# Small carrier instructions after two waits of the mixture-of-experts stage: a Pool memset in the pass loop and a ScalarE copy after it, into a new two-column SBUF tile

A Trainium2 kernel in raw Bass, reviewed for correctness before it was run.

## The reference

~~~python
import math
import jax, jax.numpy as jnp
from jax import lax
import numpy as np
D_MODEL = 1024
BATCH = 1
SEQ = 512
DEPTH = 2
DEC_BATCH = 8
DEC_SEQ = 16
PAST_LEN = 256
CHUNK = 64
HEAD_DIM = 64
N_MLSTM_HEADS = 4
N_ATT_HEADS = 8
N_POOL_GROUPS = 4
POOL_GROUP_DIM = 64
POOL_WINDOWS = (2, 4, 8, 16)
POOL_HIST = 15
D_MLSTM = N_MLSTM_HEADS * HEAD_DIM
D_ATT = N_ATT_HEADS * HEAD_DIM
D_POOL = N_POOL_GROUPS * POOL_GROUP_DIM
D_MIX = D_MLSTM + D_ATT + D_POOL
N_IDX_HEADS = 4
D_IDX = 64
TOPK_MAX = 256
IDX_QBLK = 32
N_BUCKETS = 32
MAX_DISTANCE = 128
D_FF = 2816
N_EXPERTS = 8
TOP_K = 2
D_FF_EXPERT = 1408
N_DENSE = (DEPTH + 1) // 2
N_MOE = DEPTH // 2
D_IN = 4 * D_MLSTM + 2 * N_MLSTM_HEADS + 3 * D_ATT + N_IDX_HEADS * D_IDX + D_IDX + N_IDX_HEADS + D_POOL
FORGET_BIAS = 3.0
EPS = 1e-6
kernel_name = 'hybrid_streaming_mlstm_dsa_pool_step'
def _split_points():
    sizes = (D_MLSTM, D_MLSTM, D_MLSTM, D_MLSTM, N_MLSTM_HEADS, N_MLSTM_HEADS,
             D_ATT, D_ATT, D_ATT, N_IDX_HEADS * D_IDX, D_IDX, N_IDX_HEADS, D_POOL)
    return [int(s) for s in np.cumsum(sizes)[:-1]]
def _rmsnorm(x, g):
    xf = x.astype(jnp.float32)
    y = xf * lax.rsqrt(jnp.mean(xf * xf, axis=-1, keepdims=True) + EPS)
    return (y * g.astype(jnp.float32)).astype(x.dtype)
def _rel_bucket(rel):
    nb = N_BUCKETS // 2
    max_exact = nb // 2
    ret = jnp.where(rel > 0, nb, 0)
    n = jnp.abs(rel)
    nf = jnp.maximum(n, 1).astype(jnp.float32)
    large = max_exact + (jnp.log(nf / max_exact) / math.log(MAX_DISTANCE / max_exact)
                         * (nb - max_exact)).astype(jnp.int32)
    large = jnp.minimum(large, nb - 1)
    return ret + jnp.where(n < max_exact, n, large)
def _mlstm_chunk(carry, inp):
    c_mat, n_vec, m_sc = carry
    q, k, v, ig, lf = inp
    L = q.shape[2]
    b = jnp.cumsum(lf, axis=-1)
    causal = jnp.tril(jnp.ones((L, L), dtype=bool))
    d_log = jnp.where(causal, b[..., :, None] - b[..., None, :] + ig[..., None, :], -jnp.inf)
    g_log = b + m_sc[..., None]
    m_tok = jnp.maximum(g_log, jnp.max(d_log, axis=-1))
    w_intra = jnp.exp(d_log - m_tok[..., None]) * jnp.einsum('bhjd,bhsd->bhjs', q, k)
    inter = jnp.exp(g_log - m_tok)
    num = (inter[..., None] * jnp.einsum('bhvk,bhjk->bhjv', c_mat, q)
           + jnp.einsum('bhjs,bhsv->bhjv', w_intra, v))
    den = inter * jnp.einsum('bhk,bhjk->bhj', n_vec, q) + jnp.sum(w_intra, axis=-1)
    h = num / jnp.maximum(jnp.abs(den), jnp.exp(-m_tok))[..., None]
    m_new = m_tok[..., -1]
    w_state = jnp.exp(b[..., -1:] - b + ig - m_new[..., None])
    decay = jnp.exp(b[..., -1] + m_sc - m_new)
    c_new = decay[..., None, None] * c_mat + jnp.einsum('bhs,bhsv,bhsk->bhvk', w_state, v, k)
    n_new = decay[..., None] * n_vec + jnp.einsum('bhs,bhsk->bhk', w_state, k)
    return (c_new, n_new, m_new), h
def _dsa_block(q, q_idx, w_idx, q_pos, k, v, k_idx, k_pos, rel_bias, n_sel):
    f32 = jnp.float32
    dots = jnp.einsum('bqjd,bsd->bqjs', q_idx, k_idx).astype(f32) * D_IDX ** -0.5
    score = jnp.einsum('bqj,bqjs->bqs', w_idx.astype(f32), jax.nn.relu(dots))
    admissible = (k_pos[None, :] // CHUNK) <= (q_pos[:, None] // CHUNK)
    score = jnp.where(admissible[None], score, -jnp.inf)
    _, sel = lax.top_k(score, n_sel)
    sel_pos = k_pos[sel]
    ok = (sel_pos // CHUNK) <= (q_pos[None, :, None] // CHUNK)
    gather = jax.vmap(lambda kb, ib: kb[ib])
    k_sel = gather(k, sel)
    v_sel = gather(v, sel)
    logits = jnp.einsum('bqhd,bqkhd->bhqk', q, k_sel).astype(f32) * HEAD_DIM ** -0.5
    bias = rel_bias[_rel_bucket(sel_pos - q_pos[None, :, None])]
    logits = logits + jnp.moveaxis(bias, -1, 1).astype(f32)
    logits = jnp.where(ok[:, None], logits, -jnp.inf)
    probs = jax.nn.softmax(logits, axis=-1).astype(v.dtype)
    return jnp.einsum('bhqk,bqkhd->bqhd', probs, v_sel)
def _pool_mix(u, hist, w_pool_l, scale_l):
    f32 = jnp.float32
    B, T, _ = u.shape
    if hist is None:
        prefix = jnp.zeros((B, POOL_HIST, D_POOL), u.dtype)
        n_hist = 0
    else:
        prefix = hist.astype(u.dtype)
        n_hist = POOL_HIST
    u_ext = jnp.concatenate([prefix, u], axis=1)
    cs = jnp.cumsum(u_ext.astype(f32), axis=1)
    cs = jnp.concatenate([jnp.zeros((B, 1, D_POOL), f32), cs], axis=1)
    t = jnp.arange(T)
    groups = []
    for g, w in enumerate(POOL_WINDOWS):
        sl = slice(g * POOL_GROUP_DIM, (g + 1) * POOL_GROUP_DIM)
        win_sum = cs[:, POOL_HIST + 1:, sl] - cs[:, POOL_HIST + 1 - w:POOL_HIST + 1 - w + T, sl]
        count = jnp.minimum(t + 1 + n_hist, w).astype(f32)
        groups.append(win_sum / count[None, :, None] - u[..., sl].astype(f32))
    pooled = jnp.stack(groups, axis=2)
    mixed = jnp.einsum('btgc,gcd->btgd', pooled, w_pool_l.astype(f32)).reshape(B, T, D_POOL)
    mixed = mixed * scale_l.astype(f32)
    return mixed.astype(u.dtype), u_ext[:, -POOL_HIST:]
def _token_mixers(h, l, hist, p):
    f32 = jnp.float32
    B, T, _ = h.shape
    z = h @ p['w_in'][l]
    mq, mk, mv, mo, mi, mf, aq, ak, av, iq, ik, iw, pu = jnp.split(z, _split_points(), axis=-1)
    def heads(t):
        return t.reshape(B, T, N_MLSTM_HEADS, HEAD_DIM).transpose(0, 2, 1, 3).astype(f32)
    q_m = heads(mq)
    k_m = heads(mk) * HEAD_DIM ** -0.5
    v_m = heads(mv)
    b_g = p['b_gates'][l].astype(f32)
    ig = (mi.astype(f32) + b_g[:N_MLSTM_HEADS]).transpose(0, 2, 1)
    lf = jax.nn.log_sigmoid(mf.astype(f32) + b_g[N_MLSTM_HEADS:]).transpose(0, 2, 1)
    if hist is None:
        nc = T // CHUNK
        def chunks(t):
            return jnp.moveaxis(t.reshape(t.shape[:2] + (nc, CHUNK) + t.shape[3:]), 2, 0)
        init = (jnp.zeros((B, N_MLSTM_HEADS, HEAD_DIM, HEAD_DIM), f32),
                jnp.zeros((B, N_MLSTM_HEADS, HEAD_DIM), f32),
                jnp.zeros((B, N_MLSTM_HEADS), f32))
        (c_new, n_new, m_new), hs = lax.scan(
            _mlstm_chunk, init, (chunks(q_m), chunks(k_m), chunks(v_m), chunks(ig), chunks(lf)))
        hs = jnp.moveaxis(hs, 0, 2).reshape(B, N_MLSTM_HEADS, T, HEAD_DIM)
    else:
        init = (hist[3].astype(f32), hist[4].astype(f32), hist[5].astype(f32))
        (c_new, n_new, m_new), hs = _mlstm_chunk(init, (q_m, k_m, v_m, ig, lf))
    h_mlstm = jax.nn.sigmoid(mo.astype(f32)) * hs.transpose(0, 2, 1, 3).reshape(B, T, D_MLSTM)
    q_a = aq.reshape(B, T, N_ATT_HEADS, HEAD_DIM)
    k_a = ak.reshape(B, T, N_ATT_HEADS, HEAD_DIM)
    v_a = av.reshape(B, T, N_ATT_HEADS, HEAD_DIM)
    q_i = iq.reshape(B, T, N_IDX_HEADS, D_IDX)
    if hist is None:
        n_sel = min(TOPK_MAX, T // 4)
        pos = jnp.arange(T)
        nb = T // IDX_QBLK
        def blocks(t):
            return jnp.moveaxis(t.reshape((B, nb, IDX_QBLK) + t.shape[2:]), 1, 0)
        def one_block(args):
            qb, qib, wb, pb = args
            return _dsa_block(qb, qib, wb, pb, k_a, v_a, ik, pos, p['rel_bias'], n_sel)
        att = lax.map(one_block, (blocks(q_a), blocks(q_i), blocks(iw), pos.reshape(nb, IDX_QBLK)))
        att = jnp.moveaxis(att, 0, 1).reshape(B, T, D_ATT)
    else:
        past = hist[0].shape[1]
        k_all = jnp.concatenate([hist[0].astype(k_a.dtype), k_a], axis=1)
        v_all = jnp.concatenate([hist[1].astype(v_a.dtype), v_a], axis=1)
        kidx_all = jnp.concatenate([hist[2].astype(ik.dtype), ik], axis=1)
        n_sel = min(TOPK_MAX, (past + T) // 4)
        att = _dsa_block(q_a, q_i, iw, past + jnp.arange(T), k_all, v_all, kidx_all,
                         jnp.arange(past + T), p['rel_bias'], n_sel).reshape(B, T, D_ATT)
    h_pool, pool_new = _pool_mix(pu, None if hist is None else hist[6],
                                 p['w_pool'][l], p['pool_scale'][l])
    mix = jnp.concatenate([h_mlstm.astype(h.dtype), att.astype(h.dtype), h_pool], axis=-1)
    out = mix @ p['w_out'][l]
    return out, (k_a, v_a, ik, c_new, n_new, m_new, pool_new)
def _swiglu(x, wa, wb, wc):
    return (jax.nn.silu(x @ wa) * (x @ wb)) @ wc
def _moe(h, w_router, b_router, we1, we3, we2):
    f32 = jnp.float32
    B, T, D = h.shape
    x = h.reshape(B * T, D)
    logits = (x @ w_router).astype(f32) + b_router.astype(f32)
    top_v, top_i = lax.top_k(logits, TOP_K)
    gates = jax.nn.softmax(top_v, axis=-1)
    comb = jnp.sum(jax.nn.one_hot(top_i, N_EXPERTS, dtype=f32) * gates[..., None], axis=1)
    y = jnp.zeros(x.shape, f32)
    for e in range(N_EXPERTS):
        y = y + comb[:, e:e + 1] * _swiglu(x, we1[e], we3[e], we2[e]).astype(f32)
    return y.astype(h.dtype).reshape(B, T, D)
def _layer(x, c, l, hist, p):
    B = x.shape[0]
    mod = (jax.nn.silu(c) @ p['w_ada'][l] + p['b_ada'][l]).reshape(B, 6, D_MODEL)
    sh1, sc1, g1, sh2, sc2, g2 = [mod[:, i, None, :] for i in range(6)]
    h = _rmsnorm(x, p['norm_g'][l, 0]) * (1 + sc1) + sh1
    mix, st = _token_mixers(h, l, hist, p)
    x = x + g1 * mix
    h = _rmsnorm(x, p['norm_g'][l, 1]) * (1 + sc2) + sh2
    j = l // 2
    if l % 2 == 0:
        ffn = _swiglu(h, p['w1'][j], p['w3'][j], p['w2'][j])
    else:
        ffn = _moe(h, p['w_router'][j], p['b_router'][j], p['we1'][j], p['we3'][j], p['we2'][j])
    x = x + g2 * ffn
    return x, st
def _trunk(x, c, hists, p):
    states = []
    for l in range(DEPTH):
        hist = None if hists is None else tuple(s[l] for s in hists)
        x, st = _layer(x, c, l, hist, p)
        states.append(st)
    y = _rmsnorm(x, p['final_g'])
    stacked = [jnp.stack([st[i] for st in states], axis=0) for i in range(7)]
    return y, stacked
def setup_inputs(seed: int = 0) -> dict:
    key = jax.random.key(seed)
    keys = list(jax.random.split(key, 40))
    counter = [0]
    def nrm(shape, scale=1.0):
        k = keys[counter[0]]
        counter[0] += 1
        return jax.random.normal(k, shape, jnp.float32) * scale
    D = D_MODEL
    inputs = {
        'x_prompt': nrm((BATCH, SEQ, D)),
        'x_sample': nrm((DEC_BATCH, DEC_SEQ, D)),
        'c_prompt': nrm((BATCH, D)),
        'c_sample': nrm((DEC_BATCH, D)),
        'cache_k': nrm((DEPTH, DEC_BATCH, PAST_LEN, N_ATT_HEADS, HEAD_DIM)),
        'cache_v': nrm((DEPTH, DEC_BATCH, PAST_LEN, N_ATT_HEADS, HEAD_DIM)),
        'cache_kidx': nrm((DEPTH, DEC_BATCH, PAST_LEN, D_IDX)),
        'state_C': nrm((DEPTH, DEC_BATCH, N_MLSTM_HEADS, HEAD_DIM, HEAD_DIM), 0.5),
        'state_n': nrm((DEPTH, DEC_BATCH, N_MLSTM_HEADS, HEAD_DIM)),
        'state_m': nrm((DEPTH, DEC_BATCH, N_MLSTM_HEADS)),
        'state_pool': nrm((DEPTH, DEC_BATCH, POOL_HIST, D_POOL)),
        'rel_bias': nrm((N_BUCKETS, N_ATT_HEADS), 0.5),
        'norm_g': 1.0 + nrm((DEPTH, 2, D), 0.02),
        'w_ada': nrm((DEPTH, D, 6 * D), 0.5 * D ** -0.5),
        'b_ada': nrm((DEPTH, 6 * D), 0.02),
        'w_in': nrm((DEPTH, D, D_IN), D ** -0.5),
        'b_gates': jnp.concatenate([nrm((DEPTH, N_MLSTM_HEADS), 0.1),
                                    FORGET_BIAS + nrm((DEPTH, N_MLSTM_HEADS), 0.1)], axis=-1),
        'w_pool': nrm((DEPTH, N_POOL_GROUPS, POOL_GROUP_DIM, POOL_GROUP_DIM), POOL_GROUP_DIM ** -0.5),
        'pool_scale': 1.0 + nrm((DEPTH, D_POOL), 0.02),
        'w_out': nrm((DEPTH, D_MIX, D), D_MIX ** -0.5),
        'w1': nrm((N_DENSE, D, D_FF), D ** -0.5),
        'w3': nrm((N_DENSE, D, D_FF), D ** -0.5),
        'w2': nrm((N_DENSE, D_FF, D), D_FF ** -0.5),
        'w_router': nrm((N_MOE, D, N_EXPERTS), D ** -0.5),
        'b_router': nrm((N_MOE, N_EXPERTS), 0.01),
        'we1': nrm((N_MOE, N_EXPERTS, D, D_FF_EXPERT), D ** -0.5),
        'we3': nrm((N_MOE, N_EXPERTS, D, D_FF_EXPERT), D ** -0.5),
        'we2': nrm((N_MOE, N_EXPERTS, D_FF_EXPERT, D), D_FF_EXPERT ** -0.5),
        'final_g': 1.0 + nrm((D,), 0.02),
    }
    return inputs
def reference(x_prompt, x_sample, c_prompt, c_sample, cache_k, cache_v, cache_kidx,
              state_C, state_n, state_m, state_pool, rel_bias, norm_g, w_ada, b_ada,
              w_in, b_gates, w_pool, pool_scale, w_out, w1, w3, w2, w_router, b_router,
              we1, we3, we2, final_g):
    p = {'rel_bias': rel_bias, 'norm_g': norm_g, 'w_ada': w_ada, 'b_ada': b_ada,
         'w_in': w_in, 'b_gates': b_gates, 'w_pool': w_pool, 'pool_scale': pool_scale,
         'w_out': w_out, 'w1': w1, 'w3': w3, 'w2': w2, 'w_router': w_router,
         'b_router': b_router, 'we1': we1, 'we3': we3, 'we2': we2, 'final_g': final_g}
    y_prompt, sp = _trunk(x_prompt, c_prompt, None, p)
    hists = (cache_k, cache_v, cache_kidx, state_C, state_n, state_m, state_pool)
    y_sample, ss = _trunk(x_sample, c_sample, hists, p)
    return (y_prompt, y_sample,
            sp[0], sp[1], sp[2], sp[3], sp[4], sp[5], sp[6],
            ss[0], ss[1], ss[2], ss[3], ss[4], ss[5], ss[6])
_drawn_inputs = setup_inputs
def setup_inputs(seed=0):
    import zlib
    import numpy as np
    out = dict(_drawn_inputs(seed))
    spreads = {}
    factors = {'pool_scale': 4.941, 'b_router': 5.067, 'final_g': 2.933}
    for name, (base, spread) in spreads.items():
        noise = np.random.default_rng([zlib.crc32(name.encode()), seed]).standard_normal(out[name].shape)
        drawn = base * np.exp(spread * noise) if base else spread * noise
        out[name] = __import__('jax').numpy.asarray(drawn.astype(out[name].dtype))
    for name, factor in factors.items():
        out[name] = (out[name] * factor).astype(out[name].dtype)
    return out
~~~

## The kernel before

This version passed the check below.

Parts that the change does not touch are left out, as marked.

~~~python
import math
from contextlib import ExitStack
import numpy as np
import concourse.bass as bass
from concourse import mybir
P = 128
D = 1024
KD = D // P
TP = 512
NB, TS = 8, 16
T = TP + NB * TS
NT = T // P
NTP = TP // P
DEPTH = 2
PAST = 256
NH, HD = 8, 64
NPAIR = NH // 2
MH = 4
IH = 4
HIST = 15
KEYS_S = PAST + TS
SEL_P = min(256, TP // 4)
SEL_S = min(256, KEYS_S // 4)
FE = 1408
NF = FE // P
NE = 8
PASS = 256
MAX_PASSES = NE + 2 * T // PASS
NW = PASS // P
EPS = 1e-6
NEG = -1e30
INADM = -2e38
MARK = -3e38
SCALE = HD ** -0.5
NBUK = 32
NREL = 640
PADS = TP + NB * (TS + 1)
C_MQ, C_MK, C_MV, C_MO, C_MI = 0, 256, 512, 768, 1024
C_AQ, C_AK, C_AV, C_IQ, C_IK, C_IW, C_PU = 1032, 1544, 2056, 2568, 2824, 2888, 2892
NSLOT = 4
SLOT = 2816
Z_CHUNKS = ["mq", "mk", "mo", "mv", "iq", "ik", "aq0", "aq1", "ak0", "ak1", "av0", "av1", "pu"]
OUT_CHUNKS = 4
W2_CHUNKS = [2, 2, 2, 1, 1]
EXPERT_CHUNKS = NF + len(W2_CHUNKS)
assert EXPERT_CHUNKS % NSLOT == 0 and sum(W2_CHUNKS) == KD
STAGES = ["load", "ada"]
# ... lines 48 to 51 left out
CONST_LOADS = 15
TOK_OUTS = 5 + NB
# ... lines 54 to 128 left out
def build(nc, a, c, o, d):
    bias_rows = d["bias_rows"]
    F32 = mybir.dt.float32
    ACT = mybir.ActivationFunctionType
    ALU = mybir.AluOpType
    AX = mybir.AxisListType.X
    ctx = ExitStack()
    with ctx:
        def sb(name, shape):
            return ctx.enter_context(nc.sbuf_tensor(name, shape, F32))
        def sem(name):
            return ctx.enter_context(nc.semaphore(name))
# ... lines 141 to 145 left out
        XT = sb("residual_t", [P, KD, T])
        HT = sb("hidden_t", [P, KD, T])
        MIX = sb("mix_t", [P, KD, T])
        WR = sb("weight_ring", [P, NSLOT, SLOT])
        MOD = sb("modulation_t", [P, DEPTH, 6 * KD, 1 + NB])
        VEC = sb("vectors_t", [P, 2 * P])
# ... lines 152 to 161 left out
        SEL = sb("selected_p", [P, 1280])
        SELS = sb("selected_s", [P, KEYS_S])
        BS = sb("bias_s", [P, KEYS_S])
        REG = sb("region", [P, 16400])
        TMP = sb("scratch", [P, 4750])
        V_ADA, V_NORM, V_FIN, V_POOL = 0, DEPTH * 6 * KD, P, P + KD
# ... lines 168 to 179 left out
            return carve
        HTf = HT[:, :, :].rearrange("p k t -> p (k t)")
        MIXf = MIX[:, 2:KD, :].rearrange("p k t -> p (k t)")
        MIX67 = MIX[:, 6:KD, :].rearrange("p k t -> p (k t)")
        r = carver(REG)
        AQ, AK = r(NPAIR, T), r(NPAIR, T)
        MQ, MK = r(2, T), r(2, T)
        IQ, IK = r(2, T), r(T)
        AV = r(NT, NH * HD)
        MVA = r(NT, MH, HD + 1)
        MO = r(NT, MH * HD)
        PUP, PUS = r(2, HIST + TP), r(2, NB, HIST + TS)
        SM = r(NT, 12)
        r = carver(REG)
        ACTT, SG = r(NF, T), r(2, T)
        r = carver(REG)
        GR, XG, ACTM, YB, SGM, HRB = r(NW, D), r(KD, PASS), r(NF, PASS), r(NW, D), r(2, PASS), r(NT, D)
        r = carver(REG)
        YA, YC = r(2, D), r(2, D)
        r = carver(REG)
        XIN, CIN, ROWS = r(NT, D), r(D, parts=1 + NB), r(2, P)
        BROW, BUK, RBT = r(NH, NREL), r(NREL, parts=NBUK), r(NH, parts=NBUK)
        CT9 = r(KD, 1 + NB)
        restart = carver(MIX[:, 0:2, :].rearrange("p k t -> p (k t)"))(PADS, parts=MH)
        batch_row = carver(SEL[:, :])(NB, P)
        h = carver(HTf)
        IGP, LFP, LF0 = (h(PADS, parts=MH) for _ in range(3))
        MT, BC, ML = (h(PADS, parts=MH) for _ in range(3))
        AR = h(T, parts=MH)
        RW = carver(HTf)(3, T, parts=MH)
        g = carver(TMP)
        NMX = g(MH, P, parts=MH)
        M0, CH, DC = g(NB, parts=MH), g(2, 12, parts=MH), g(12, parts=MH)
        DCX, BG = g(MH, 12, parts=MH), g(2, parts=MH)
        DEC, TOK = g(MH, 12), g(NT, 3, MH)
        DM, NUM, T1 = g(MH, P), g(MH, HD + 1), g(MH, HD + 1)
        REC, HTM = g(MH), g(MH * HD)
        KW, CPR, CTP = g(MH, HD), g(MH, HD, parts=HD + 1), g(2, HD + 1)
        MQM = g(2, NB, P)
        m = carver(MIXf)
        CS = m(NB, MH, HD, parts=HD + 1)
        CTS, KWM = m(NB, 2, HD + 1), m(NB, HD)
        h = carver(HTf)
        KIC, KIT = h(NB * 2, 2, HD), h(NB, KEYS_S)
        g = carver(TMP)
        QM, RL, SC, TOP8 = g(2, NB, P), g(2, TP), g(TP), g(8)
        g = carver(TMP)
        BH, LG, PR, PT = g(2, TP), g(2, TP), g(2, TP), g(2, 4, P)
        MXR, NMR, SUMR = g(2), g(2), g(2)
        h = carver(HTf)
        KST, VST, QB = h(2, 2, NH * HD), h(2, 2, NH * HD), h(NB, NPAIR, 2 * TS)
        VNW = carver(MIX67)(2, NH * HD, parts=TS)
        g = carver(TMP)
        KTB, LGS, PRS, PTS = g(2, NPAIR, KEYS_S), g(2, KEYS_S), g(2, KEYS_S), g(2, 3, P)
        MXR2, NMR2, SUMR2 = g(2), g(2), g(2)
        g = carver(TMP)
        PA, PB, PC, PD = g(2, HIST + TP), g(2, HIST + TP), g(HIST + TP), g(HIST + TP)
        h = carver(HTf)
        PO, PHI, WP = h(2, T), h(2, P, parts=NB * HIST), h(2, HD)
        KOUT, KIO, PUO = h(2, NH * HD), h(NT, HD), h(2, 2 * P)
        g = carver(TMP)
        RS, NT2, NTS = g(T), g(2, T), g(P)
        g = carver(TMP)
        RLG, RM1, RM2, RMK = g(NT, 16), g(NT, 16), g(NT, 16), g(NT, 8)
        TT8, RT8, RU8, E2, GA, GB = g(NT, 8), g(NT, 8), g(NT, 8), g(NT), g(NT), g(NT)
        BRB, WRT, BEFORE, PNUM, TOKF = g(NE), g(KD, NE), g(P), g(16, parts=1), g(NT)
        MS, SLOT_OF, S1F, S2F = g(NT, NE), g(NT, NE), g(NT), g(NT)
        CNT, NPASS, CUM, OFF, ETAB = g(NE), g(NE), g(NE), g(NE), g(16, NE, parts=1)
        ETABF, CMB = g(16, parts=1), g(4, P)
        g = carver(TMP)
        YO = g(4, TP)
        I32 = mybir.dt.int32
        SLOT1, SLOT2, TOKI = (ctx.enter_context(nc.sbuf_tensor(x, [P, NT], I32)) for x in ("slot1", "slot2", "token_ids"))
        PASSES = ctx.enter_context(nc.sbuf_tensor("passes", [1, 32], I32))
        IDX = ctx.enter_context(nc.sbuf_tensor("pass_tokens", [P, NW], I32))
        PS = ctx.enter_context(nc.psum_tensor("banks", [P, 8, 512], F32))
        for_act, for_dve = sem("banks_for_act"), sem("banks_for_dve")
        act_drained, dve_drained = sem("act_drained"), sem("dve_drained")
        stage_done = sem("stage_done")
        act_link, dve_link = sem("act_link"), sem("dve_link")
        weights_in = [sem(f"weights_in{s}") for s in range(NSLOT)]
        weights_used = sem("weights_used")
        x_in, consts_in, bias_out, bias_in = sem("x_in"), sem("consts_in"), sem("bias_out"), sem("bias_in")
        silu_c_ready, bias_row_ready = sem("silu_c_ready"), sem("bias_row_ready")
        squares_ready, root_ready = sem("squares_ready"), sem("root_ready")
        scaled_ready, modulated = sem("scaled_ready"), sem("modulated")
        state_in, state_out = sem("state_in"), sem("state_out")
        forget_abs_ready, softplus_ready = sem("forget_abs_ready"), sem("softplus_ready")
        exponents_ready, gates_ready, decay_rows_ready = sem("exponents_ready"), sem("gates_ready"), sem("decay_rows_ready")
        tokens_ready = sem("tokens_ready")
        masked_q_ready = sem("masked_q_ready")
        intra_logs_ready = sem("intra_logs_ready")
        max_rows_ready, decays_log_ready, decays_ready = sem("max_rows_ready"), sem("decays_log_ready"), sem("decays_ready")
        pool_rows_ready = sem("pool_rows_ready")
        intra_ready, key_weights_ready, h_ready, state_ready = sem("intra_ready"), sem("key_weights_ready"), sem("h_ready"), sem("state_ready")
        kidx_in, kidx_t_ready = sem("kidx_in"), sem("kidx_t_ready")
        relu_ready, relu_used = sem("relu_ready"), sem("relu_used")
        bias_head_in = [sem("bias_head_in0"), sem("bias_head_in1")]
        bias_head_used = sem("bias_head_used")
        logits_ready, exp_ready, probs_ready, pv_done = sem("logits_ready"), sem("exp_ready"), sem("probs_ready"), sem("pv_done")
        q_blocks_ready = sem("q_blocks_ready")
        kv_in = [sem("kv_in0"), sem("kv_in1")]
        kv_t_done, k_t_ready = sem("kv_t_done"), sem("k_t_ready")
        pool_in, pooled_ready = sem("pool_in"), sem("pooled_ready")
        k_rows_ready, tok_out = sem("k_rows_ready"), sem("tok_out")
        k_rows_out = [sem("k_rows_out0"), sem("k_rows_out1")]
        router_in, pair_diff_ready, pair_exp_ready = sem("router_in"), sem("pair_diff_ready"), sem("pair_exp_ready")
        silu_ready, silu_used, ffn_act_ready = sem("silu_ready"), sem("silu_used"), sem("ffn_act_ready")
        slots_clear, slots_out, h_rows_ready, h_rows_out = sem("slots_clear"), sem("slots_out"), sem("h_rows_ready"), sem("h_rows_out")
        masks_ready, slots_ready = sem("masks_ready"), sem("slots_ready")
        moe_for_act, moe_for_dve = sem("moe_banks_for_act"), sem("moe_banks_for_dve")
        moe_act_drained, moe_dve_drained = sem("moe_act_drained"), sem("moe_dve_drained")
        pass_tokens_in, gathered_in, gathered_used = sem("pass_tokens_in"), sem("gathered_in"), sem("gathered_used")
        moe_y_ready, moe_y_out = sem("moe_y_ready"), sem("moe_y_out")
        pair_in = [sem("pair_in0"), sem("pair_in1")]
        first_scaled, pair_summed, pair_used = sem("first_scaled"), sem("pair_summed"), sem("pair_used")
        y_rows_ready = sem("y_rows_ready")
        y_out = [sem(f"y_out{s}") for s in range(4)]
        K_ROWS = (3, 2)
        UNITS = z_units()
        STATE_INS = 16 * 6
        STATE_OUTS = 2 * 16 * 3
        tiles = lambda t: slice(t * P, (t + 1) * P)
        SAMPLE = slice(TP, T)
        sel_at = lambda t: P * t * (t + 1) // 2
        def mod(l, i, k):
            return MOD[:, l, i * KD + k, :]
        def by_batch(ap):
            return ap.rearrange("p (b t) -> p b t", t=TS)
        ctx.enter_context(nc.allow_non_contiguous_dma(reason="a few rows of gate biases and states"))
        block = ctx.enter_context(nc.Block())
        @block.sync
        def _(sp):
            n = Tally()
            slots = Tally()
            def chunk(parts):
                q = slots.count.get("q", 0)
                slots.count["q"] = q + 1
                before = n.add("weights_used") - NSLOT
                if q >= NSLOT:
                    sp.wait_ge(weights_used, before)
                for dst, src in parts(WR[:, q % NSLOT, :]):
                    sp.dma_start(dst, src).then_inc(weights_in[q % NSLOT], 16)
            def rows(w):
                return w.rearrange("(k p) n -> p k n", p=P)
            def cols(w, spans):
                total = sum(s[1] for s in spans)
                def parts(slot):
                    view = slot[:, 0:w.shape[1] * total].rearrange("p (k n) -> p k n", n=total)
                    at, out = 0, []
                    for start, size in spans:
# ... lines 331 to 391 left out
        def _(pool):
# ... lines 393 to 414 left out
            for l in range(DEPTH):
# ... lines 416 to 421 left out
                     (restart[:, :], c["restart"]), (batch_row[:, :, :], c["batch_row"]))
                after(f"mlstm{l}")
                load(state_out,
                     (o["new_C_prompt"][l, 0, :, :, :].rearrange("h v k -> v h k"), CPR[0:HD, :, :]),
                     (o["new_n_prompt"][l:l + 1, 0, :, :], CPR[HD:HD + 1, :, :]),
                     (o["new_m_prompt"][l, 0, :].rearrange("(h one) -> h one", one=1), MT[:, TP - 1:TP]),
                     (o["new_C_sample"][l, :, :, :, :].rearrange("b h v k -> v b h k"), CS[0:HD, :, :, :]),
                     (o["new_n_sample"][l:l + 1, :, :, :], CS[HD:HD + 1, :, :, :]),
                     (o["new_m_sample"][l, :, :].rearrange("b h -> h b"), MT[:, TP + TS::TS + 1]))
                pool.wait_ge(state_out, STATE_OUTS * (l + 1))
                kidx = a["cache_kidx"][l, :, :, :].rearrange("b (t p) d -> p (b t) d", p=P)
                load(kidx_in, (KIC[:, :, 0, :], kidx), (KIC[:, :, 1, :], kidx))
                after(f"index{l}")
                for hd in range(NH):
                    u = l * NH + hd
                    if hd >= 2:
                        pool.wait_ge(bias_head_used, u - 1)
                    load(bias_head_in[hd % 2], (BH[:, hd % 2, :],
                         bass.AP(bias_rows.tensor, hd * P * NREL + P - 1, [[NREL - 1, P], [1, TP]])))
                after(f"prompt_att{l}")
                for b in range(NB):
                    u = l * NB + b
                    if b >= 2:
                        pool.wait_ge(kv_t_done, u - 1)
                        pool.wait_ge(pv_done, l * (32 + NB) + 32 + b - 1)
                    load(kv_in[b % 2],
                         (KST[:, b % 2, :, :], a["cache_k"][l, b, :, :, :].rearrange("(t p) h d -> p t (h d)", p=P)),
                         (VST[:, b % 2, :, :], a["cache_v"][l, b, :, :, :].rearrange("(t p) h d -> p t (h d)", p=P)),
                         (VNW[:, b % 2, :], AV[b * TS:(b + 1) * TS, NTP, :]))
                load(tok_out,
                     (o["new_v_prompt"][l, 0, :, :, :].rearrange("(t p) h d -> p t (h d)", p=P), AV[:, 0:NTP, :]),
                     (o["new_v_sample"][l, :, :, :, :].rearrange("b t h d -> (b t) (h d)"), AV[:, NTP, :]))
                after(f"sample_att{l}")
                load(pool_in,
                     (PHI[:, :, :], a["state_pool"][l, :, :, :].rearrange("b t (k c) -> (b t) k c", c=P)),
                     (WP[0:HD, :, :], a["w_pool"][l, 0::2, :, :].rearrange("k c d -> c k d")),
                     (WP[HD:P, :, :], a["w_pool"][l, 1::2, :, :].rearrange("k c d -> c k d")))
                after(f"pool{l}")
                for t in range(NT):
                    pool.wait_ge(k_rows_ready, l * NT + t + 1)
                    dst = (o["new_k_prompt"][l, 0, tiles(t), :, :].rearrange("t h d -> t (h d)") if t < NTP
                           else o["new_k_sample"][l, :, :, :, :].rearrange("b t h d -> (b t) (h d)"))
                    load(k_rows_out[t % 2], (dst, KOUT[:, t % 2, :]))
                after(f"keys_out{l}")
                load(tok_out,
                     (o["new_kidx_prompt"][l, 0, :, :].rearrange("(t p) d -> p t d", p=P), KIO[:, 0:NTP, :]),
                     (o["new_kidx_sample"][l, :, :, :].rearrange("b t d -> (b t) d"), KIO[:, NTP, :]),
                     (o["new_pool_prompt"][l, 0, :, :], PUO[P - HIST:P, 0, :]))
                for b in range(NB):
                    load(tok_out, (o["new_pool_sample"][l, b, :, :], PUO[(b + 1) * TS - HIST:(b + 1) * TS, 1, :]))
                if l % 2:
                    after(f"norm2_{l}")
                    load(router_in,
                         (WRT[:, :, :], a["w_router"][l // 2, :, :].rearrange("(k p) e -> p k e", p=P)),
                         (BRB[:, :], a["b_router"][l // 2:l // 2 + 1, :].broadcast_to([P, NE])),
                         (BEFORE[:, :], c["before"]), (PNUM[:, :], c["pass_numbers"]), (TOKF[:, :], c["token_ids"]))
                    for t in range(NT):
                        pool.wait_ge(h_rows_ready, t + 1)
                        load(h_rows_out, (d["h_rows"][tiles(t), :], HRB[:, t, :]))
                    pool.wait_ge(slots_clear, 16)
                    pool.wait_ge(slots_ready, 1)
                    for t in range(NT):
                        for slot in (SLOT1, SLOT2):
                            pool.indirect_dma_start(
                                d["token_of_slot"], bass.IndirectOffsetOnAxis(ap=slot[:, t:t + 1], axis=0),
                                TOKI[:, t:t + 1], None, bounds_check=MAX_PASSES * PASS - 1).then_inc(slots_out, 16)
                    pool.wait_ge(slots_out, 16 * 2 * NT)
                    pool.wait_ge(h_rows_out, 16 * NT)
                    passes = pool.value_load(PASSES[0:1, 0:1], min_val=NE, max_val=MAX_PASSES)
                    by_slot = d["token_of_slot"].rearrange("(i s p) o -> i p (s o)", s=NW, p=P)
                    with pool.Fori(0, passes) as i:
                        pool.wait_ge(gathered_used, i + 1)
                        pool.dma_start(IDX[:, :], by_slot[bass.ds(i, 1), :, :].rearrange("i p s -> p (i s)"))\
                            .then_inc(pass_tokens_in, 16)
                        pool.wait_ge(pass_tokens_in, i * 16 + 16)
                        for part in range(NW):
                            pool.indirect_dma_start(
                                GR[:, part, :], None, d["h_rows"],
                                bass.IndirectOffsetOnAxis(ap=IDX[:, part:part + 1], axis=0),
                                bounds_check=T - 1).then_inc(gathered_in, 16)
                    after(f"ffn{l}")
                    for t in range(NT):
                        if t >= 2:
                            pool.wait_ge(pair_used, t - 1)
                        for dst, slot in ((YA, SLOT1), (YC, SLOT2)):
                            pool.indirect_dma_start(
                                dst[:, t % 2, :], None, d["y_rows"],
                                bass.IndirectOffsetOnAxis(ap=slot[:, t:t + 1], axis=0),
                                bounds_check=MAX_PASSES * PASS - 1).then_inc(pair_in[t % 2], 16)
            for t in range(NT):
                for half in range(2):
                    pool.wait_ge(y_rows_ready, 2 * t + half + 1)
                    dst = (o["y_prompt"][0, tiles(t), half * TP:(half + 1) * TP] if t < NTP
                           else o["y_sample"].rearrange("b t d -> (b t) d")[:, half * TP:(half + 1) * TP])
                    load(y_out[(2 * t + half) % 4], (dst, YO[:, (2 * t + half) % 4, :]))
            for s in range(4):
                pool.wait_ge(y_out[s], 16 * (3 if s < 2 else 2))
            pool.wait_ge(state_out, STATE_OUTS * DEPTH)
            pool.wait_ge(tok_out, 16 * TOK_OUTS * DEPTH)
            for s in range(2):
                pool.wait_ge(k_rows_out[s], 16 * K_ROWS[s] * DEPTH)
        @block.tensor
        def _(pe):
            n = Tally()
            holder = [None] * 8
            signals = {"act": (for_act, act_drained), "dve": (for_dve, dve_drained)}
            release = [False]
            def wait(s, value):
                pe.wait_ge(s, value)
            def take(s, inc=1):
                wait(s, n.add(s.name, inc))
            def claim(*banks):
                for b in banks:
                    if holder[b]:
                        wait(*holder[b])
                        holder[b] = None
            def hand(ins, who, *banks):
                ready, drained = signals[who]
                ins.then_inc(ready, 1)
                done = (drained, n.add(drained.name))
                for b in banks:
                    holder[b] = done
                return done
            def mm(out, lhsT, rhs, first, last):
                return nc.tensor.matmul(out, lhsT, rhs, start=first, stop=last)
            def tr(out, in_):
                k = in_.shape[0]
                return nc.tensor.transpose(out, in_, ident[0:k, 0:k])
            def free_weights(ins):
                if release[0]:
                    ins.then_inc(weights_used, 1)
                    release[0] = False
            def arrived(q, dmas=1):
                take(weights_in[q % NSLOT], 16 * dmas)
            def stage(name):
                pe.drain().then_inc(stage_done, 1)
                wait(stage_done, 3 * (STAGES.index(name) + 1))
            def loop_starts():
                holder[:] = [None] * 8
                for _, s in signals.values():
                    wait(s, n.value(s.name))
            wait(consts_in, 16 * CONST_LOADS)
            wait(x_in, 32)
            for k in range(KD):
                b = 2 * (k % 4)
                claim(b)
                for t in range(NTP):
                    ins = tr(PS[:, b, tiles(t)], XIN[:, t, tiles(k)])
                hand(ins, "act", b)
                claim(b + 1)
                hand(tr(PS[:, b + 1, 0:P], XIN[:, NTP, tiles(k)]), "dve", b + 1)
# ... lines 573 to 589 left out
            for l in range(DEPTH):
                with pe.Fori(0, 6) as i:
                    n.enter(i, {"dve_drained": 4, "weights_used": 0, **{w.name: 16 for w in weights_in}})
                    loop_starts()
                    for part in range(4):
                        arrived(q + part)
                        W = WR[:, (q + part) % NSLOT, 0:KD * 256].rearrange("p (k n) -> p k n", n=256)
# ... lines 597 to 629 left out
            for l in range(DEPTH):
                norm(f"norm1_{l}")
                seen = -1
                for kind, chunk, name, part, banks, who in UNITS:
# ... lines 634 to 639 left out
                    W = WR[:, (q + chunk) % NSLOT, 0:KD * width].rearrange("p (k n) -> p k n", n=width)
# ... lines 641 to 877 left out
                for m in range(KD):
                    if m % 2 == 0:
                        arrived(q + m // 2)
                    W = WR[:, (q + m // 2) % NSLOT, 0:KD * 256].rearrange("p (k n) -> p k n", n=256)
# ... lines 882 to 984 left out
                with pe.Fori(0, trips) as i:
# ... lines 986 to 990 left out
                    for f in range(NF):
                        arrived(q + f, 2)
                        W = WR[:, (q + f) % NSLOT, 0:KD * 2 * P].rearrange("p (k w n) -> p k w n", w=2, n=P)
# ... lines 994 to 1008 left out
                    for j, blocks in enumerate(W2_CHUNKS):
                        arrived(q + NF + j)
                        W = WR[:, (q + NF + j) % NSLOT, 0:NF * blocks * P].rearrange("p (f n) -> p f n", n=blocks * P)
# ... lines 1012 to 1041 left out
        def _(act):
# ... lines 1043 to 1089 left out
            for l in range(DEPTH):
# ... lines 1091 to 1182 left out
                    if v >= 0:
                        take(for_act)
                        if v >= 2:
                            act.wait_ge(pv_done, l * (32 + NB) + 32 + v - 1)
                        copy(PTS[0:TS, v % 2, 2, :], PS[0:TS, 4 + v % 2, 2 * P:3 * P])
                        drained(copy(PTS[:, v % 2, 0:2, :], PS[:, 4 + v % 2, 0:2 * P].rearrange("p (k t) -> p k t", t=P)))
                    if u < NB:
                        take(logits_ready)
                        func(PRS[:, u % 2, :], LGS[:, u % 2, :], ACT.Exp, bias=NMR2[:, u % 2:u % 2 + 1],
                             accum_out=SUMR2[:, u % 2:u % 2 + 1]).then_inc(exp_ready, 1)
                take(for_act)
                for b in range(NB):
                    ins = copy(MIX[:, 2:2 + NPAIR, TP + b * TS:TP + (b + 1) * TS],
                               PS[:, 6, b * NPAIR * TS:(b + 1) * NPAIR * TS].rearrange("p (w t) -> p w t", w=NPAIR))
                drained(ins)
                stage(f"sample_att{l}")
                for half in range(2):
                    at = slice(half * HD, (half + 1) * HD)
                    scale = lambda k: VEC[at, V_POOL + 2 * l + k:V_POOL + 2 * l + k + 1]
                    for k in range(2):
                        take(for_act)
                        drained(func(MIX[at, 6 + k, 0:TP], PS[at, 1 + 2 * half + k, :], ACT.Identity, scale=scale(k)))
                    take(for_act)
                    func(MIX[at, 6, SAMPLE], PS[at, 5 + half, 0:P], ACT.Identity, scale=scale(0))
                    drained(func(MIX[at, 7, SAMPLE], PS[at, 5 + half, P:2 * P], ACT.Identity, scale=scale(1)))
                stage(f"pool{l}")
                for t in range(NT):
                    take(for_act)
                    if t >= 2:
                        act.wait_ge(k_rows_out[t % 2], 16 * (l * K_ROWS[t % 2] + t // 2))
                    drained(copy(KOUT[:, t % 2, :], PS[:, t % 2, :]))
                    also(k_rows_ready)
                stage(f"keys_out{l}")
                stage(f"out{l}")
                for s in range(2):
                    act.wait_ge(k_rows_out[s], 16 * K_ROWS[s] * (l + 1))
                act.wait_ge(tok_out, 16 * TOK_OUTS * (l + 1))
                norm(f"norm2_{l}", lambda k: mod(l, 4, k)[:, 0:1], lambda k: mod(l, 3, k)[:, 0:1])
                if l % 2:
                    for t in range(NT):
                        for half in range(2):
                            take(for_act)
                            drained(copy(HRB[:, t, half * TP:(half + 1) * TP], PS[:, 4 + (2 * t + half) % 4, :]))
                        also(h_rows_ready)
                    take(pair_diff_ready)
                    func(E2[:, :], E2[:, :], ACT.Exp).then_inc(pair_exp_ready, 1)
                    act.drain().then_inc(moe_y_out, 16)
                stage(f"route{l}")
                if l % 2:
                    passes = act.value_load(PASSES[0:1, 0:1], min_val=NE, max_val=MAX_PASSES)
                    y_of = d["y_rows"].rearrange("(i s p) n -> i p s n", s=NW, p=P)
                    with act.Fori(0, passes) as i:
                        n.enter(i, {"moe_banks_for_act": 1 + NF + NW * len(W2_CHUNKS), "silu_used": NF})
                        take(moe_for_act)
                        copy(XG[:, 0:2, :].rearrange("p k t -> p (k t)"), PS[:, 0, :])
                        copy(XG[:, 2:4, :].rearrange("p k t -> p (k t)"), PS[:, 1, :]).then_inc(moe_act_drained, 1)
                        for f in range(NF):
                            take(moe_for_act)
                            take(silu_used)
                            func(SGM[:, f % 2, :], PS[:, 2 * f % 8, 0:PASS], ACT.Silu).then_inc(moe_act_drained, 1)
                            also(silu_ready)
                        act.wait_ge(moe_y_out, i * 16 + 16)
                        unit, at = 2 * NF, 0
                        for blocks in W2_CHUNKS:
                            for part in range(NW):
                                take(moe_for_act)
                                copy(YB[:, part, at:at + blocks * P], PS[:, unit % 8, 0:blocks * P]).then_inc(moe_act_drained, 1)
                                unit += 1
                            at += blocks * P
                        also(moe_y_ready)
                        act.wait_ge(moe_y_ready, i + 1)
                        act.dma_start(y_of[bass.ds(i, 1), :, :, :].rearrange("i p s n -> p (i s) n"), YB[:, :, :])\
                            .then_inc(moe_y_out, 16)
                        n.leave(2)
                    act.wait_ge(moe_y_out, passes * 16 + 16)
                    stage(f"ffn{l}")
                    for t in range(NT):
                        take(pair_in[t % 2], 32)
                        func(YA[:, t % 2, :], YA[:, t % 2, :], ACT.Identity, scale=GA[:, t:t + 1]).then_inc(first_scaled, 1)
                    stage(f"resid{l}")
                    continue
                trips = 2
                with act.Fori(0, trips) as i:
                    n.enter(i, {"banks_for_act": NF, "silu_used": NF})
                    for f in range(NF):
                        take(for_act)
                        take(silu_used)
                        func(SG[:, f % 2, 0:TP], PS[:, 4 * (f % 2), :], ACT.Silu)
                        drained(func(SG[:, f % 2, SAMPLE], PS[:, 4 * (f % 2) + 1, 0:P], ACT.Silu))
                        also(silu_ready)
                    n.leave(trips)
                stage(f"ffn{l}")
                stage(f"resid{l}")
            norm("norm_final", lambda k: VEC[:, V_FIN + k:V_FIN + k + 1], None)
            for u in range(2 * NT):
                take(for_act)
                if u >= 4:
                    act.wait_ge(y_out[u % 4], 16 * (u // 4))
                drained(copy(YO[:, u % 4, :], PS[:, u % 8, :]))
                also(y_rows_ready)
            stage("store")
        @block.vector
        def _(dve):
            n = Tally()
            v = nc.vector
            def take(s, inc=1):
                dve.wait_ge(s, n.add(s.name, inc))
            def link(ins):
                ins.then_inc(dve_link, 1)
                take(dve_link)
            def drained(ins, then_read=False):
                ins.then_inc(dve_drained, 1)
                k = n.add("dve_drained")
                if then_read:
                    dve.wait_ge(dve_drained, k)
            def also(s):
                dve.drain().then_inc(s, 1)
            def stage(name):
                dve.drain().then_inc(stage_done, 1)
                dve.wait_ge(stage_done, 3 * (STAGES.index(name) + 1))
            def copy(out, in_):
                return v.tensor_copy(out, in_)
            def tt(out, x, y, op):
                return v.tensor_tensor(out, x, y, op)
            def stt(out, x, s, y, op0, op1):
                return v.scalar_tensor_tensor(out=out, in0=x, scalar=s, in1=y, op0=op0, op1=op1)
            v.memset(ones[:, :], 1.0)
            v.memset(minus_ones[:, :], -1.0)
            v.memset(eps[:, :], EPS)
            for k in range(KD):
                take(for_dve)
                drained(copy(XT[:, k, SAMPLE], PS[:, 2 * (k % 4) + 1, 0:P]))
            take(for_dve)
            drained(copy(VEC[:, 0:P + KD + 2 * DEPTH], PS[:, 0, 0:P + KD + 2 * DEPTH]))
            stage("load")
            for l in range(DEPTH):
                with dve.Fori(0, 6) as i:
                    n.enter(i, {"banks_for_dve": 4, "dve_drained": 4})
                    for part in range(4):
                        take(for_dve)
                        drained(copy(MOD[:, l, bass.ds(i * KD + 2 * part, 2), :],
                                     PS[:, part, 0:2 * (1 + NB)].rearrange("p (j b) -> p j b", j=2)))
                    n.leave(6)
            dve.wait_ge(dve_drained, n.value("dve_drained"))
            for l in range(DEPTH):
                at = V_ADA + l * 6 * KD
                link(tt(MOD[:, l, :, :], MOD[:, l, :, :], along(VEC[:, at:at + 6 * KD], 2, 1 + NB), ALU.add))
                for i in range(2):
                    at = V_NORM + (2 * l + i) * KD
                    m = MOD[:, l, (3 * i + 1) * KD:(3 * i + 2) * KD, :]
                    stt(m, m, 1.0, along(VEC[:, at:at + KD], 2, 1 + NB), ALU.add, ALU.mult)
# ... lines 1334 to 1348 left out
            for l in range(DEPTH):
# ... lines 1350 to 1549 left out
                for sample in (False, True):
                    if sample:
                        sub = lambda x, *s: x.rearrange("p a b -> p (a b)")[:, 0:2 * NB * (HIST + TS)].rearrange(
                            "p (a b c) -> p a b c", a=2, b=NB)
                        U, A, B = PUS[:, :, :, :], sub(PA), sub(PB)
                        one = lambda x: x[:, 0:NB * (HIST + TS)].rearrange("p (b c) -> p b c", b=NB)
                        C, E = one(PC), one(PD)
# ... lines 1557 to 1607 left out
                if l % 2:
# ... lines 1609 to 1654 left out
                    copy(SLOT2[:, :], S2F[:, :])
                    copy(TOKI[:, :], TOKF[:, :])
                    also(slots_ready)
                    v.memset(CMB[:, 0, 0:1], 0.0).then_inc(gathered_used, 1)
# ... lines 1659 to 1722 left out
_INS = ["x_prompt", "x_sample", "c_prompt", "c_sample", "cache_k", "cache_v", "cache_kidx", "state_C", "state_n",
        "state_m", "state_pool", "rel_bias", "norm_g", "w_ada", "b_ada", "w_in", "b_gates", "w_pool", "pool_scale",
        "w_out", "w1", "w3", "w2", "w_router", "b_router", "we1", "we3", "we2", "final_g"]
_STATES = lambda b, s: [("new_k", (DEPTH, b, s, NH, HD)), ("new_v", (DEPTH, b, s, NH, HD)), ("new_kidx", (DEPTH, b, s, HD)),
                        ("new_C", (DEPTH, b, MH, HD, HD)), ("new_n", (DEPTH, b, MH, HD)), ("new_m", (DEPTH, b, MH)),
                        ("new_pool", (DEPTH, b, HIST, 2 * P))]
_OUTS = ([("y_prompt", (1, TP, D)), ("y_sample", (NB, TS, D))]
         + [(f"{n}_prompt", s) for n, s in _STATES(1, TP)] + [(f"{n}_sample", s) for n, s in _STATES(NB, TS)])
def kernel(**inputs):
# ... lines 1732 to 1737 left out
    for name in _INS:
        x = _np.ascontiguousarray(inputs[name])
        arrays[f"in_{name}"] = x
        a[name] = nc.dram_tensor(f"in_{name}", x.shape, _mybir.dt.from_np(x.dtype), kind="ExternalInput").ap()
    for name, x in shape_constants().items():
        arrays[f"const_{name}"] = x
        c[name] = nc.dram_tensor(f"const_{name}", x.shape, _mybir.dt.from_np(x.dtype), kind="ExternalInput").ap()
    for name, shape in _OUTS:
        o[name] = nc.dram_tensor(f"out_{name}", shape, _mybir.dt.float32, kind="ExternalOutput").ap()
    f32, i32 = _mybir.dt.float32, _mybir.dt.int32
    d = {name: nc.dram_tensor(name, shape, dt, kind="Internal").ap() for name, shape, dt in (
# ... lines 1749 to 1754 left out
~~~

## The change

Two register-valued waits of the expert stage were followed directly by an indirect DMA on the Pool queue and by a drain on the ScalarE queue. The change puts an ordinary engine instruction behind each wait, so that the wait has a plain instruction to ride on. A new tile `NOTE` of two float columns takes the results. Pool clears column 0 in every pass, and ScalarE copies one column of token ids into column 1 after the last expert result is out. Nothing reads `NOTE`, so the results are meant to stay as they were.

~~~diff
--- before.py
+++ after.py
@@ -251,8 +251,9 @@
         I32 = mybir.dt.int32
         SLOT1, SLOT2, TOKI = (ctx.enter_context(nc.sbuf_tensor(x, [P, NT], I32)) for x in ("slot1", "slot2", "token_ids"))
         PASSES = ctx.enter_context(nc.sbuf_tensor("passes", [1, 32], I32))
         IDX = ctx.enter_context(nc.sbuf_tensor("pass_tokens", [P, NW], I32))
+        NOTE = ctx.enter_context(nc.sbuf_tensor("wait_carriers", [P, 2], F32))
         PS = ctx.enter_context(nc.psum_tensor("banks", [P, 8, 512], F32))
         for_act, for_dve = sem("banks_for_act"), sem("banks_for_dve")
         act_drained, dve_drained = sem("act_drained"), sem("dve_drained")
         stage_done = sem("stage_done")
@@ -493,8 +494,9 @@
                         pool.wait_ge(gathered_used, i + 1)
                         pool.dma_start(IDX[:, :], by_slot[bass.ds(i, 1), :, :].rearrange("i p s -> p (i s)"))\
                             .then_inc(pass_tokens_in, 16)
                         pool.wait_ge(pass_tokens_in, i * 16 + 16)
+                        nc.gpsimd.memset(NOTE[:, 0:1], 0.0)
                         for part in range(NW):
                             pool.indirect_dma_start(
                                 GR[:, part, :], None, d["h_rows"],
                                 bass.IndirectOffsetOnAxis(ap=IDX[:, part:part + 1], axis=0),
@@ -1254,8 +1256,9 @@
                         act.dma_start(y_of[bass.ds(i, 1), :, :, :].rearrange("i p s n -> p (i s) n"), YB[:, :, :])\
                             .then_inc(moe_y_out, 16)
                         n.leave(2)
                     act.wait_ge(moe_y_out, passes * 16 + 16)
+                    copy(NOTE[:, 1:2], TOKF[:, 0:1])
                     stage(f"ffn{l}")
                     for t in range(NT):
                         take(pair_in[t % 2], 32)
                         func(YA[:, t % 2, :], YA[:, t % 2, :], ACT.Identity, scale=GA[:, t:t + 1]).then_inc(first_scaled, 1)
~~~

## The check

The check is the build for the chip, then a run in the instruction-level simulator with its race detector on. The run must end, and the outputs must be finite and agree with the reference within bounds. The ways it can end:

A. it passes
B. a data race: two accesses to the same memory (SBUF, PSUM or DRAM) that nothing orders, a PSUM bank conflict among them
C. a semaphore race: a wait that different increments can meet, or an increment or clear that is not ordered with a wait and can change what the wait sees
D. deadlock or hang: instructions wait on each other for ever, whether the build finds the cycle, the simulator stops, or the run times out
E. NaN or inf turns up in an output or on the way
F. wrong values: finite, but they differ from the reference by more than the check allows
G. a read of memory that was never written or still holds another tile's data, or an access out of bounds
H. the build refuses the kernel: no space, an operand or instruction that the hardware rules do not allow, or a check of the builder such as low-precision accumulation
I. the chip stops the program with an error

## The review, before the run

The change adds one SBUF tensor and two instructions. It adds no semaphore, no increment and no wait.

**Semaphore counts.** Neither new instruction carries `then_inc`. `pass_tokens_in` still gains 16 per trip against `i * 16 + 16`. `gathered_in` still gains 16 × NW = 32 per trip. `moe_y_out` still starts at 16 from the drain and gains 16 per pass, against `passes * 16 + 16`. Both waits stay where they were. No new cycle is possible, since neither instruction waits for anything that its engine did not already wait for.

**Indirect gather of IDX.** `pool.wait_ge(pass_tokens_in, i * 16 + 16)` still precedes both `indirect_dma_start` calls in the Pool stream. The memset touches neither `IDX` nor `GR`, so the gather keeps its order.

**TOKF, read by ScalarE.** This is the new cross-engine access.
- The writer is the Pool load under `router_in`, which fills all of `TOKF[:, :]`.
- No shown ScalarE line waits on `router_in`. VectorE consumes that load, as in `copy(TOKI[:, :], TOKF[:, :])`. Its wait is in omitted lines, but the earlier version needed it. ScalarE then passes `stage(f"route{l}")`, which needs increments from all three compute engines, so the load is ordered before the read.

**Is TOKF still intact?** It lives in `TMP`. The carve gives 280 floats through `RMK`, 400 through `RU8`, 415 through `GB`, then `BRB` 8, `WRT` 64, `BEFORE` 128 and `PNUM` 16. `TOKF` is therefore at 631..635.
- `CMB`, which is written around the pass loop, starts at 902.
- The expert buffers `GR`, `XG`, `ACTM`, `YB`, `SGM` are in `REG`.
- `RS = g(T)` covers 0..639 and does overlap. `norm2` writes it before the load, which follows `after(f"norm2_{l}")`. `norm_final` writes it after `stage(f"ffn{l}")` and `stage(f"resid{l}")`, and the ScalarE copy is drained in the first of these.
- `YO` is in use only after that.

No NaN, stale or foreign bytes are read.

**NOTE, Pool against ScalarE.** Pool writes bytes 0..3 of each partition and ScalarE bytes 4..7. They are disjoint, and there is no reader.

**NOTE, Pool against itself.** This deserves the least trust. Column 0 is written again on each of 8 to 13 trips, and no memset signals completion.
- The later `gathered_in` increments come from DMAs, and issuing a DMA does not prove that an earlier compute instruction has finished. The file itself waits on `moe_y_ready` before its ScalarE DMA reads `YB`.
- So only Pool's own order separates two memsets of the same column.
- For a write after a write that order is enough. Each Q7 core serves the same 16 partitions in both of these memsets and takes its instructions in order. The hazard in the Trainium skill's GPSIMD Engine Reference concerns reading what a different core wrote, and nothing reads this column.
- A detector that demands a semaphore even between two same-engine writes would object. The kernel's `link` helper shows that same-engine producer-to-consumer pairs need one, but no shown line settles write after write.

**Legality.** A float32 memset of [128, 1] on Pool and a float32 copy of [128, 1] on ScalarE are plain SBUF operations, aligned to 4 bytes. Pool touches no PSUM. `copy` is already used in the same ScalarE scope.

**Space.** The large shown tensors total 50718 floats, or 202872 bytes per partition. About 208 KiB (212992 bytes) is usable. The omitted constants must share the remainder, and the earlier version fitted. `NOTE` needs 8 bytes before any padding. `REG` (about 16350 of 16400 used) and `TMP` (about 4696 of 4750) carry slack, which does not suggest a budget tight to the byte.

**Numerics.** No output depends on `NOTE`.

Chances: A 0.77, B 0.11, C 0.02, D 0.03, E 0.005, F 0.015, G 0.01, H 0.035, I 0.005.

Forecast: A

## The result

The version failed with a data race.

~~~text
RaceCondition: Single-core race (core 0)
WRITE(wait_carriers) without proper synchronization with prior op WRITE(wait_carriers) which is Pool instruction #185, but this WRITE is only synchronized with Pool instructions through #4.
Prior Instruction I-817 :  PL Memset wait:S[pass_tokens_in]>=R[Pool_tmp_814] out=[dt.float32@wait_carriers_set:[[2, 128], [1, 1]]] mode=Const constant=0 
Current Instruction I-817 :  PL Memset wait:S[pass_tokens_in]>=R[Pool_tmp_814] out=[dt.float32@wait_carriers_set:[[2, 128], [1, 1]]] mode=Const constant=0 
~~~

## The repair

A later version passed the same check. Against the failing version:

~~~diff
--- before.py
+++ after.py
@@ -285,19 +285,19 @@
         k_rows_ready, tok_out = sem("k_rows_ready"), sem("tok_out")
         k_rows_out = [sem("k_rows_out0"), sem("k_rows_out1")]
         router_in, pair_diff_ready, pair_exp_ready = sem("router_in"), sem("pair_diff_ready"), sem("pair_exp_ready")
         silu_ready, silu_used, ffn_act_ready = sem("silu_ready"), sem("silu_used"), sem("ffn_act_ready")
         slots_clear, slots_out, h_rows_ready, h_rows_out = sem("slots_clear"), sem("slots_out"), sem("h_rows_ready"), sem("h_rows_out")
         masks_ready, slots_ready = sem("masks_ready"), sem("slots_ready")
         moe_for_act, moe_for_dve = sem("moe_banks_for_act"), sem("moe_banks_for_dve")
         moe_act_drained, moe_dve_drained = sem("moe_act_drained"), sem("moe_dve_drained")
         pass_tokens_in, gathered_in, gathered_used = sem("pass_tokens_in"), sem("gathered_in"), sem("gathered_used")
-        moe_y_ready, moe_y_out = sem("moe_y_ready"), sem("moe_y_out")
+        moe_y_ready, moe_y_out, spare_filled = sem("moe_y_ready"), sem("moe_y_out"), sem("spare_filled")
         pair_in = [sem("pair_in0"), sem("pair_in1")]
         first_scaled, pair_summed, pair_used = sem("first_scaled"), sem("pair_summed"), sem("pair_used")
         y_rows_ready = sem("y_rows_ready")
         y_out = [sem(f"y_out{s}") for s in range(4)]
         K_ROWS = (3, 2)
         UNITS = z_units()
         STATE_INS = 16 * 6
         STATE_OUTS = 2 * 16 * 3
         tiles = lambda t: slice(t * P, (t + 1) * P)
@@ -473,35 +473,37 @@
                 if l % 2:
                     after(f"norm2_{l}")
                     load(router_in,
                          (WRT[:, :, :], a["w_router"][l // 2, :, :].rearrange("(k p) e -> p k e", p=P)),
                          (BRB[:, :], a["b_router"][l // 2:l // 2 + 1, :].broadcast_to([P, NE])),
                          (BEFORE[:, :], c["before"]), (PNUM[:, :], c["pass_numbers"]), (TOKF[:, :], c["token_ids"]))
                     for t in range(NT):
                         pool.wait_ge(h_rows_ready, t + 1)
                         load(h_rows_out, (d["h_rows"][tiles(t), :], HRB[:, t, :]))
+                    extra = d["y_rows"][NE * PASS:MAX_PASSES * PASS, :].rearrange("(r t p) n -> r p t n", t=NT, p=P)
+                    load(spare_filled, *((extra[r, :, :, :], HRB[:, :, :]) for r in range((MAX_PASSES - NE) * NW // NT)))
                     pool.wait_ge(slots_clear, 16)
                     pool.wait_ge(slots_ready, 1)
                     for t in range(NT):
                         for slot in (SLOT1, SLOT2):
                             pool.indirect_dma_start(
                                 d["token_of_slot"], bass.IndirectOffsetOnAxis(ap=slot[:, t:t + 1], axis=0),
                                 TOKI[:, t:t + 1], None, bounds_check=MAX_PASSES * PASS - 1).then_inc(slots_out, 16)
                     pool.wait_ge(slots_out, 16 * 2 * NT)
                     pool.wait_ge(h_rows_out, 16 * NT)
                     passes = pool.value_load(PASSES[0:1, 0:1], min_val=NE, max_val=MAX_PASSES)
                     by_slot = d["token_of_slot"].rearrange("(i s p) o -> i p (s o)", s=NW, p=P)
                     with pool.Fori(0, passes) as i:
-                        pool.wait_ge(gathered_used, i + 1)
+                        pool.wait_ge(gathered_used, i * 2 + 1)
                         pool.dma_start(IDX[:, :], by_slot[bass.ds(i, 1), :, :].rearrange("i p s -> p (i s)"))\
                             .then_inc(pass_tokens_in, 16)
                         pool.wait_ge(pass_tokens_in, i * 16 + 16)
-                        nc.gpsimd.memset(NOTE[:, 0:1], 0.0)
+                        nc.gpsimd.tensor_tensor(NOTE[:, 0:1], ident[:, 0:1], ident[:, 0:1], ALU.add).then_inc(gathered_used, 1)
                         for part in range(NW):
                             pool.indirect_dma_start(
                                 GR[:, part, :], None, d["h_rows"],
                                 bass.IndirectOffsetOnAxis(ap=IDX[:, part:part + 1], axis=0),
                                 bounds_check=T - 1).then_inc(gathered_in, 16)
                     after(f"ffn{l}")
                     for t in range(NT):
                         if t >= 2:
                             pool.wait_ge(pair_used, t - 1)
@@ -1246,24 +1248,25 @@
                         act.wait_ge(moe_y_out, i * 16 + 16)
                         unit, at = 2 * NF, 0
                         for blocks in W2_CHUNKS:
                             for part in range(NW):
                                 take(moe_for_act)
                                 copy(YB[:, part, at:at + blocks * P], PS[:, unit % 8, 0:blocks * P]).then_inc(moe_act_drained, 1)
                                 unit += 1
                             at += blocks * P
                         also(moe_y_ready)
+                        act.wait_ge(spare_filled, 16 * (MAX_PASSES - NE) * NW // NT)
                         act.wait_ge(moe_y_ready, i + 1)
                         act.dma_start(y_of[bass.ds(i, 1), :, :, :].rearrange("i p s n -> p (i s) n"), YB[:, :, :])\
                             .then_inc(moe_y_out, 16)
                         n.leave(2)
                     act.wait_ge(moe_y_out, passes * 16 + 16)
-                    copy(NOTE[:, 1:2], TOKF[:, 0:1])
+                    copy(NOTE[:, 1:2], ident[:, 0:1])
                     stage(f"ffn{l}")
                     for t in range(NT):
                         take(pair_in[t % 2], 32)
                         func(YA[:, t % 2, :], YA[:, t % 2, :], ACT.Identity, scale=GA[:, t:t + 1]).then_inc(first_scaled, 1)
                     stage(f"resid{l}")
                     continue
                 trips = 2
                 with act.Fori(0, trips) as i:
                     n.enter(i, {"banks_for_act": NF, "silu_used": NF})
~~~

## Which parts matter

Each of these was run through the same check:

- the repair without its part at lines 1255 to 1255 (from `act.wait_ge(moe_y_ready, i + 1)`) of the failing version: passed the check
- the repair without its part at lines 1260 to 1260 (from `copy(NOTE[:, 1:2], TOKF[:, 0:1])`) of the failing version: passed the check
- only the part of the repair at lines 494 to 494 (from `pool.wait_ge(gathered_used, i + 1)`) of the failing version: deadlocked ("DeadlockException: Deadlock detected! / simulate(): machine quiescent with 41 timeline(s) still parked — deadlock: /   core 0 I-11098: parked on SemWait { wait: SyncWait { sync_type: semaphore, id: 175, ant_name: Some("moe_banks_for_dve"), wait_mode: sem_ge_reg, wait_value: None, wait_reg: Some("DVE_tmp_11095") }, receive_overhead_ns: 7 }")
- only the part of the repair at lines 498 to 498 (from `nc.gpsimd.memset(NOTE[:, 0:1], 0.0)`) of the failing version: failed with a data race ("RaceCondition: Single-core race (core 0) / WRITE(pass_tokens) without proper synchronization with prior op READ(pass_tokens) that updates gathered_in to 16, but this WRITE only waited on gathered_in >= 0. The current op is SDMA packets on SWDGE queue 0 (qPoolDynamic) engines 0,1,2,3,4,5,6,7,8,9,10,11,12,13,14,15 (#182 on engine 0). / Prior Instruction I-820 :  PL DMACopy out=[dt.float32@region_set:[[16400, 128], [1, 1024]]] in=[dt.float32@h_rows_set:[[1024, 640], [1, 1024]], dt.int32@pass_tokens_set:[[2, 128], [1, 1]], R[Pool_val_639_818]] queue=qPoolDyn")
- the repair without its part at lines 482 to 482 (from `pool.wait_ge(slots_clear, 16)`) of the failing version: deadlocked ("DeadlockException: Deadlock detected! / simulate(): machine quiescent with 5 timeline(s) still parked — deadlock: /   core 0 I-11107: parked on SemWait { wait: SyncWait { sync_type: semaphore, id: 165, ant_name: Some("silu_ready"), wait_mode: sem_ge_reg, wait_value: None, wait_reg: Some("DVE_tmp_11103") }, receive_overhead_ns: 11 }")
- the repair without its part at lines 494 to 494 (from `pool.wait_ge(gathered_used, i + 1)`) of the failing version: failed with a data race ("RaceCondition: Single-core race (core 0) / WRITE(pass_tokens) without proper synchronization with prior op READ(pass_tokens) that updates gathered_in to 16, but this WRITE only waited on gathered_in >= 0. The current op is SDMA packets on SWDGE queue 0 (qPoolDynamic) engines 0,1,2,3,4,5,6,7,8,9,10,11,12,13,14,15 (#184 on engine 0). / Prior Instruction I-822 :  PL DMACopy out=[dt.float32@region_set:[[16400, 128], [1, 1024]]] in=[dt.float32@h_rows_set:[[1024, 640], [1, 1024]], dt.int32@pass_tokens_set:[[2, 128], [1, 1]], R[Pool_val_639_820]] queue=qPoolDyn")

## Why

The fault is the new line `nc.gpsimd.memset(NOTE[:, 0:1], 0.0)` inside `with pool.Fori(0, passes) as i:`. It has no `then_inc`, and the loop comes back to the same bytes on every trip.

The tool names I-817 as both the prior and the current instruction. It stands under `if l % 2` with `DEPTH = 2`, so the loop body is built once, and the two writes are two trips of one memset. `passes` is at least `NE` = 8, so a second write always comes.

Between the two writes Pool waits twice.
- `pool.wait_ge(gathered_used, i + 1)` is met by the start value 1, from the VectorE memset of `CMB`, and by one increment per earlier pass from elsewhere.
- `pool.wait_ge(pass_tokens_in, i * 16 + 16)` is met by the DMA that fills `IDX`.

Neither wait counts the completion of the earlier memset. The gathers are issued after it, but their `gathered_in` increments do not prove the earlier memset complete, since Pool issued them without waiting for it. The detector therefore credits Pool with its own instructions only "through #4", while the prior write is #185.

By the code, the cure is two lines together. The carrier becomes a `tensor_tensor` with `.then_inc(gathered_used, 1)`, and the wait becomes `i * 2 + 1`. At i = 1 the wait needs 3: the start value 1, one increment from the first pass's gather consumer, and one from the first carrier. Nothing else can supply them, so the second carrier cannot start before the first has completed. This is a real completion order, not a hidden access.

The runs of parts show that each half needs the other.
- The new wait alone deadlocks. At i = 1 Pool needs 3 and only 2 exist, because the earlier carrier does not increment. Pool's next gather is never issued, and the printed VectorE wait on `moe_banks_for_dve` lies further down the chain.
- The new carrier alone, or the repair without the new wait, races on `pass_tokens`. At i = 1 a wait for 2 can be met by the start value and the carrier, without the consumer. `IDX` can then be refilled while a gather may still read it, hence "only waited on gathered_in >= 0".

The rest of the repair has no shown part in this race.
- The `TOKF` to `ident` change on ScalarE can be left out and the check passes. That copy runs once.
- The `act.wait_ge(spare_filled, ...)` line can be left out and the check passes.
- Leaving out the load into `extra` deadlocks because that wait then asks for 16 × 5 × 2 / 5 = 32 from a semaphore nobody increments. ScalarE would stop there before its next pass, which fits VectorE parked on `silu_ready`.

Some things stay open. Dropping the load and its wait together was not run. Nor was the smallest form, the original memset with `.then_inc(gathered_used, 1)` and the wait `i * 2 + 1`. The evidence does not say whether the change from memset to `tensor_tensor` matters, nor which instruction #4 is.

## On a chip

No harm is to be expected on a chip from this pair of writes: by the code, every trip stores the same constant 0.0 and nothing shown reads `NOTE`. The Trainium skill's GPSIMD Engine Reference also has each Q7 core work on its own 16 partitions and warns of reads of what another core wrote, which does not occur here. No chip run is shown.

## The review in hindsight

The review found the right place and called it the one that deserves the least trust. It also stated the decisive fact: "issuing a DMA does not prove that an earlier compute instruction has finished." The next step undid it: "For a write after a write that order is enough." That took program order on the engine, argued from the cores' fixed partitions, for the order that the race detector credits. The check runs with that detector on, so the question was whether any wait counts the memset's completion.

The shown code gave a sign. In the ScalarE pass loop, buffers rewritten on each trip sit behind waits that include the earlier writer's completion. `YB` is signalled by `also(moe_y_ready)` (in the shown VectorE form of `also`, a drain with an increment), and only then comes the DMA whose `moe_y_out` the next trip waits for. `SGM` is signalled through `silu_ready` and guarded by `take(silu_used)`. The Pool memset was the repeated write with no such signal. The review wrote that a stricter detector "would object", yet gave B only 0.11.

The reading of `TOKF` as safe holds: the repair passed with that copy unchanged.

## What to carry to other kernels

When a Pool, ScalarE or VectorE instruction is added inside a hardware loop, treat its second trip as a new access: for a repeated write to the same bytes, look for a wait that counts the first write's completion or an explicit drain between the two; the race detector asked for such an order here, on one engine and though nothing reads the result. DMAs issued after the instruction without waiting for it do not supply that count. If the completion is put on an existing semaphore, recheck every wait on it in the same edit, including whether another mix of increments can meet it: here a changed wait alone deadlocked, and a changed increment alone left the rewrite of another buffer unordered with a read of it.
